# A change to a kernel

A Trainium2 kernel in Tile. Each change is traced through the code before it is run; then its result is given, and at the end why.

## The inputs

From the reference program:

~~~python
D_MODEL = 1024
BATCH = 1
SEQ = 512
DEPTH = 2
N_A_LAYERS = DEPTH // 2
N_B_LAYERS = DEPTH - N_A_LAYERS
CONV_WIDTH = 3
D_FF = 2816
N_HEADS = 8
QK_NOPE_DIM = 128
QK_ROPE_DIM = 64
V_HEAD_DIM = 128
Q_LORA_RANK = 512
KV_LORA_RANK = 256
ROPE_THETA = 10000.0
RMS_EPS = 1e-6
Q_BLOCK = 128
kernel_name = "yoco_shortconv_mla_convffn_trunk"
_drawn_inputs = setup_inputs
def setup_inputs(seed: int = 0) -> dict:
    key = jax.random.key(seed)
    ks = jax.random.split(key, 24)
    f32 = jnp.float32
    def w(k, shape, fan_in):
        return jax.random.normal(k, shape, f32) * (fan_in ** -0.5)
    def gain(k, shape):
        return 1.0 + 0.02 * jax.random.normal(k, shape, f32)
    return {
        "x": jax.random.normal(ks[0], (BATCH, SEQ, D_MODEL), f32),
        "a_mix_norm": gain(ks[1], (N_A_LAYERS, D_MODEL)),
        "a_w_in": w(ks[2], (N_A_LAYERS, D_MODEL, 3 * D_MODEL), D_MODEL),
        "a_conv": w(ks[3], (N_A_LAYERS, CONV_WIDTH, D_MODEL), CONV_WIDTH),
        "a_w_out": w(ks[4], (N_A_LAYERS, D_MODEL, D_MODEL), D_MODEL),
        "b_mix_norm": gain(ks[5], (N_B_LAYERS, D_MODEL)),
        "b_w_dq": w(ks[6], (N_B_LAYERS, D_MODEL, Q_LORA_RANK), D_MODEL),
        "b_q_norm": gain(ks[7], (N_B_LAYERS, Q_LORA_RANK)),
        "b_w_uq": w(ks[8], (N_B_LAYERS, Q_LORA_RANK, N_HEADS * (QK_NOPE_DIM + QK_ROPE_DIM)), Q_LORA_RANK),
        "b_w_o": w(ks[9], (N_B_LAYERS, N_HEADS * V_HEAD_DIM, D_MODEL), N_HEADS * V_HEAD_DIM),
        "kv_in_norm": gain(ks[10], (D_MODEL,)),
        "w_dkv": w(ks[11], (D_MODEL, KV_LORA_RANK + QK_ROPE_DIM), D_MODEL),
        "kv_norm": gain(ks[12], (KV_LORA_RANK,)),
        "w_ukv": w(ks[13], (KV_LORA_RANK, N_HEADS * (QK_NOPE_DIM + V_HEAD_DIM)), KV_LORA_RANK),
        "ffn_norm": gain(ks[14], (DEPTH, D_MODEL)),
        "ffn_w_up": w(ks[15], (DEPTH, D_MODEL, 2 * D_FF), D_MODEL),
        "ffn_conv": w(ks[16], (DEPTH, CONV_WIDTH, 2 * D_FF), CONV_WIDTH),
        "ffn_w_down": w(ks[17], (DEPTH, D_FF, D_MODEL), D_FF),
        "final_norm": gain(ks[18], (D_MODEL,)),
    }
def setup_inputs(seed=0):
    import zlib
    import numpy as np
    out = dict(_drawn_inputs(seed))
    spreads = {}
    factors = {'b_mix_norm': 8.0,
     'b_q_norm': 8.0,
     'kv_in_norm': 8.0,
     'kv_norm': 8.0,
     'ffn_norm': 3.442,
     'final_norm': 2.9}
    for name, (base, spread) in spreads.items():
        noise = np.random.default_rng([zlib.crc32(name.encode()), seed]).standard_normal(out[name].shape)
        drawn = base * np.exp(spread * noise) if base else spread * noise
        out[name] = __import__('jax').numpy.asarray(drawn.astype(out[name].dtype))
    for name, factor in factors.items():
        out[name] = (out[name] * factor).astype(out[name].dtype)
    return out
~~~

## The kernel

This version passes the check below. Parts that the changes do not touch are left out, as marked.

~~~python
from contextlib import ExitStack
import numpy as np
import concourse.bass as bass
import concourse.tile as tile
from concourse import mybir
from concourse.masks import make_identity
from concourse._compat import with_exitstack
F32 = mybir.dt.float32
F32R = mybir.dt.float32r
AF = mybir.ActivationFunctionType
ALU = mybir.AluOpType
AX = mybir.AxisListType
P = 128
T = 512
D = 1024
KD = D // P
DFF = 2816
NFF = DFF // P
FFN = [("p", 0), ("p", 1), ("p", 2), ("p", 3), ("Q", 4), ("Q", 6), ("D", 0, 0, 2), ("p", 8), ("Q", 9), ("Q", 11),
       ("p", 13), ("Q", 14), ("D", 1, 0, 2), ("Q", 16), ("p", 18), ("Q", 19), ("D", 2, 0, 1), ("p", 21),
       ("D", 2, 1, 2), ("D", 3, 0, 2)]
PARTS = [(0, 6), (6, 14), (14, 18), (18, 22)]
HID = 8
POOL = {"W11", "W12", "S1", "W22", "S3"}
NH = 8
EPS = 1e-6
SCALE = 192 ** -0.5
CB = 8
NEG = -3.0e38
G_MIX, G_FFN, G_KV, G_B, G_Q, G_C = 0, 8, 24, 32, 40, 44
C_A = 46
C_F = C_A + 24
NV = C_F + 2 * 3 * 2 * NFF
ORDER = [("v", 0), ("v", 1), ("r", 0), ("p", 0), ("r", 1), ("p", 1)]
for _h in range(NH):
# ... lines 36 to 43 left out
    ORDER += {3: [("w", 0, 0, 4)], 4: [("w", 0, 4, 8)], 5: [("w", 1, 0, 4)], 6: [("w", 2, 0, 4)],
              7: [("w", 2, 6, 8)]}.get(_h, [])
ORDER += [("a", 7), ("w", 3, 0, 8)]
def slots():
    out, open_ = [], None
    for what, *a in FFN:
        if what == "Q":
            out.append(("P1", a[0]))
            if open_ is not None:
                out += [("P4", open_), ("P3", open_), ("P6", a[0]), ("P2", a[0]), ("P5", a[0]), ("P7", a[0])]
            else:
                out += [("P2", a[0]), ("P6", a[0]), ("P5", a[0]), ("P7", a[0])]
            open_ = a[0]
        else:
            out.append((what, *a))
            if open_ is not None:
                out += [("P4", open_), ("P3", open_)]
                open_ = None
    return out
PROD = {"P1": ("W11", "B", True, 0), "P2": ("W12", "A", True, 2), "P6": ("S2", "B", False, 6),
        "P5": ("S1", "C", True, 4), "P7": ("S3", "B", False, 5), "P4": ("W22", "B", False, 7),
        "P3": ("S4", "C", False, 3)}
class Plan:
    def __init__(self):
        self.kinds, self.loads, self.part, self.open, self.j = [], [], [], 0, None
    def plain(self, blocks):
        for b in blocks:
            self.part.append(b)
            if len(self.part) == CB:
                self.kinds.append(("plain", []))
                self.loads.append(self.part)
                self.part = []
    def cols(self, name, m, ks):
        self.plain((name, k, m) for k in ks)
    def prod(self, p, name, j):
        assert not self.part
        kind = PROD[p][0]
        new = {"W11": ["11", "21"] + ["22"] * (not self.open), "W12": ["12"],
               "W22": ["22"] * (self.open > 1)}.get(kind, [])
        self.open += {"W11": 1, "S4": -1}.get(kind, 0)
        self.kinds.append((kind, new))
        j = {"W22": self.j}.get(kind, j)
        self.j = j
        for r in new:
            row, half = int(r[0]) - 1, int(r[1]) - 1
            self.loads.append([(name, 2 * i + half, row * NFF + j + s) for s in range(2) for i in range(KD // 2)])
def plan():
# ... lines 91 to 97 left out
    for m in range(KD):
        p.cols("wout", m, range(KD))
    def ffn(layer):
        for what, j, *h in slots():
            if what == "p":
                p.cols(f"up{layer}", j, range(KD))
                p.cols(f"up{layer}", NFF + j, range(KD))
            elif what == "D":
                for half in range(*h):
                    if layer == 0:
                        for m in range(4 * half, 4 * half + 4):
                            p.cols("dn0", m, range(*PARTS[j]))
                    else:
                        for k in range(*PARTS[j]):
                            p.plain(("dn1", k, 4 * half + c) for c in range(4))
            else:
                p.prod(what, f"up{layer}", j)
    ffn(0)
    for k in range(KD):
        p.plain(("wd", k, m) for m in range(3))
# ... lines 118 to 133 left out
    assert not p.part
    return p
class Weights:
    def __init__(self, nc, pool, src, prefetch):
        self.nc, self.pool, self.src = nc, pool, src
        self.kinds = plan().kinds
        self.n = len(self.kinds)
        self.raw, self.ready, self.done, self.pos, self.prefetch = 0, [], 0, 0, prefetch
        self.first, self.groups, self.extra = [], [], None
    def tile(self, tag, d, pool=None, bufs=3):
        return (pool or self.pool).tile([P, CB * P], d, tag=tag, name=f"{tag}{self.raw}_{len(self.ready)}", bufs=bufs)
    def load(self, t, a=0, z=CB):
        s = slice(a * P, z * P)
        self.nc.sync.dma_start(t[:, s], self.src[self.raw][:, s])
        if z == CB:
            self.raw += 1
        return t
    def raw_tile(self):
        return self.tile("wraw", F32)
    def spare(self, role):
        return self.tile("x" + role, F32, self.extra, 1)
    def split(self, raw, a=0, z=CB, engine=None):
        if a == 0:
            self.ready.append((self.tile("whi", F32R), self.tile("wlo", F32R)))
        hi, lo = (t[:, a * P:z * P] for t in self.ready[-1])
        raw = raw[:, a * P:z * P]
        self.nc.scalar.activation(hi, raw, AF.Copy)
        (engine or self.nc.vector).tensor_tensor(lo, raw, hi, op=ALU.subtract)
    def prepare(self):
        c = len(self.ready)
        (kind, new), V, G = self.kinds[c], self.nc.vector, self.nc.gpsimd
        e = G if kind in POOL or c in POOL else V
        if kind == "W11":
            self.groups.append({})
        g = self.groups[0 if kind in ("W22", "S4") else -1] if self.groups else None
        if kind != "W22":
            for r in new:
                g[r] = self.load(self.raw_tile() if r == "11" else self.spare(r))
        if kind == "plain":
            raw = self.first.pop(0) if self.first else self.load(self.raw_tile())
        elif kind == "S2":
            g["s3"], g["s2"] = self.spare("s3"), self.spare("s2")
            V.tensor_tensor(g["s3"], g["11"], g["21"], op=ALU.add)
            V.tensor_tensor(g["s2"], g["s3"], g["22"], op=ALU.add)
            raw = g["s2"]
        elif kind == "S1":
            raw = g["21"]
            self.sum(raw, g["22"])
        elif kind == "S3":
            raw = g["s3"]
        elif kind == "S4":
            raw = g["s2"]
            self.sum(raw, g["12"])
            self.groups.pop(0)
        else:
            raw = g[kind[1:]]
        self.split(raw, engine=e)
        if kind == "W22":
            for r in new:
                self.groups[-1][r] = self.load(self.spare(r))
    def sum(self, a, b):
        self.nc.vector.tensor_tensor(a, a, b, op=ALU.add)
    def ahead(self):
        while len(self.ready) < min(self.n, self.done + 1 + self.prefetch):
            self.prepare()
    def take(self, n=1):
        o = self.pos
        assert o + n <= CB and self.kinds[self.done][0] == "plain"
        self.ahead()
        hi, lo = self.ready[self.done]
        self.pos += n
        if self.pos == CB:
            self.pos, self.done = 0, self.done + 1
        return hi[:, o * P:(o + n) * P], lo[:, o * P:(o + n) * P]
    def chunk(self, kind):
        assert self.pos == 0 and self.kinds[self.done][0] == kind
        self.ahead()
        self.done += 1
        return self.ready[self.done - 1]
@with_exitstack
def trunk(ctx: ExitStack, tc: tile.TileContext, xT, wst, pvec, tabs, sign, gfin, out):
    nc = tc.nc
    V, S, G, PE = nc.vector, nc.scalar, nc.gpsimd, nc.tensor
    def open_(name, side):
        p = tc.tile_pool(name=name, bufs=1, side=side, reuse_waits="tile")
        return p, p.__enter__()
    def close(p):
        p[0].__exit__(None, None, None)
    cp = ctx.enter_context(tc.tile_pool(name="cp", bufs=1, side="left"))
    wp = ctx.enter_context(tc.tile_pool(name="wp", bufs=1, side="left"))
    ap_ = ctx.enter_context(tc.tile_pool(name="ap", bufs=1, side="left"))
    pp = ctx.enter_context(tc.tile_pool(name="pp", bufs=4, space=bass.MemoryType.PSUM))
    uid = [0]
    def nm(s):
        uid[0] += 1
        return f"{s}_{uid[0]}"
    turn_ = [0]
    def bank(tag=None):
        if tag is None:
            turn_[0] ^= 1
            tag = f"p{turn_[0]}"
        return pp.tile([P, T], F32, tag=tag, name=nm("ps"), bufs=4)
    W = Weights(nc, wp, wst, 2)
    pv = cp.tile([P, NV], F32, name="pv")
    G.dma_start(pv[:, :G_FFN], pvec[:, :G_FFN])
    ident = cp.tile([P, P], F32, name="ident")
    make_identity(nc, ident)
    ones_f = cp.tile([P, P], F32, name="ones_f")
    nc.gpsimd.memset(ones_f, 1.0)
    ones = cp.tile([P, P], F32R, name="ones")
    V.tensor_copy(ones, ones_f)
    S.activation(ones_f, ones_f, AF.Copy)
    def col(c):
        return pv[:, c:c + 1]
    def mm3(ps, w, a, start, stop):
        (wh, wl), (ah, al) = w, a
        PE.matmul(ps, wh, ah, start=start, stop=False)
        PE.matmul(ps, wh, al, start=False, stop=False)
        PE.matmul(ps, wl, ah, start=False, stop=stop)
    def gemm(slabs, mid=None, tag=None):
        ps = bank(tag)
        n = len(slabs)
        for i, a in enumerate(slabs):
            if mid and i == n // 2:
                mid()
            mm3(ps, W.take(), a, i == 0, i == n - 1)
        return ps
    def pair(pool, tag, bufs):
        return (pool.tile([P, T], F32R, tag=tag + "H", name=nm(tag + "H"), bufs=bufs),
                pool.tile([P, T], F32R, tag=tag + "L", name=nm(tag + "L"), bufs=bufs))
    def split(pool, tag, bufs, src, gain=None):
        hi, lo = pair(pool, tag, bufs)
        if gain is None:
            S.activation(hi, src, AF.Copy)
            V.tensor_tensor(lo, src, hi, op=ALU.subtract)
        else:
            S.activation(hi, src, AF.Copy, scale=gain)
            V.scalar_tensor_tensor(lo, src, gain, hi, op0=ALU.mult, op1=ALU.subtract)
        return hi, lo
    class Norm:
        def __init__(self):
            self.acc = ap_.tile([P, T], F32, tag="acc", name=nm("acc"), bufs=1)
            self.n = 0
        def add(self, src):
            if self.n == 0:
                S.activation(self.acc, src, AF.Square)
            else:
                sq = ap_.tile([P, T], F32, tag="sq", name=nm("sq"), bufs=2)
                S.activation(sq, src, AF.Square)
                V.tensor_tensor(self.acc, self.acc, sq, op=ALU.add)
            self.n += 1
        def sums(self, tag=None):
            hi, lo = (ap_.tile([P, T], F32R, tag="sq", name=nm("na"), bufs=2) for _ in range(2))
            S.activation(hi, self.acc, AF.Copy)
            V.tensor_tensor(lo, self.acc, hi, op=ALU.subtract)
            ps = bank(tag)
            PE.matmul(ps, ones, hi, start=True, stop=False)
            PE.matmul(ps, ones, lo, start=False, stop=True)
            c = ap_.tile([P, 16], F32, tag="nc", name=nm("nc"), bufs=2)
            d = ap_.tile([P, T], F32, tag="sq", name=nm("nd"), bufs=2)
            for b in range(4):
                bs = slice(b * P, b * P + P)
                V.tensor_tensor_reduce(out=d[:, bs], in0=ps[:, bs], in1=ident, scale=1.0, scalar=0.0,
                                       op0=ALU.mult, op1=ALU.add, accum_out=c[:, b:b + 1])
            v, t, r, e = (c[:, 4 * i:4 * i + 4] for i in range(4))
            V.tensor_scalar(v, v, 1.0 / (self.n * P), EPS, op0=ALU.mult, op1=ALU.add)
            S.activation(t, v, AF.Sqrt)
            V.reciprocal(r, t)
            V.tensor_tensor(t, v, r, op=ALU.mult)
            V.tensor_tensor(t, t, r, op=ALU.mult)
            V.tensor_scalar(t, t, -0.5, 1.5, op0=ALU.mult, op1=ALU.add)
            V.tensor_tensor(r, r, t, op=ALU.mult)
            rh = ap_.tile([P, 4], F32R, tag="nh", name=nm("nh"), bufs=2)
            S.activation(rh, r, AF.Copy)
            V.tensor_tensor(e, r, rh, op=ALU.subtract)
            self.d, self.r = [], ap_.tile([P, T], F32, tag="rstd", name=nm("rstd"), bufs=2)
            for x in (rh.bitcast(F32), e):
                d = ap_.tile([P, T], F32R, tag="sq", name=nm("nd"), bufs=2)
                for b in range(4):
                    V.tensor_scalar(d[:, b * P:b * P + P], ident, x[:, b:b + 1], None, op0=ALU.mult)
                self.d.append(d)
        def spread(self, tag=None):
            ps = bank(tag)
            for i, d in enumerate(self.d):
                PE.matmul(ps, ones, d, start=i == 0, stop=i == 1)
            S.activation(self.r, ps, AF.Copy)
    def conv(pool, tag, src, c, step, bufs=2):
        o = pool.tile([P, T], F32, tag=tag, name=nm(tag), bufs=bufs)
        S.activation(o, src, AF.Copy, scale=col(c + 2 * step))
        V.scalar_tensor_tensor(o[:, 1:], src[:, :T - 1], col(c + step), o[:, 1:], op0=ALU.mult, op1=ALU.add)
        V.scalar_tensor_tensor(o[:, 2:], src[:, :T - 2], col(c), o[:, 2:], op0=ALU.mult, op1=ALU.add)
        return o
    def scaled(pool, tag, ps, r, bufs=2):
        o = pool.tile([P, T], F32, tag=tag, name=nm(tag), bufs=bufs)
        V.tensor_tensor(o, ps, r, op=ALU.mult)
        return o
    def start_x(xp):
        return [tuple(xp.tile([P, 8 * 256], F32R, tag="x" + t, name=nm("x" + t), bufs=KD // 2) for t in "HL")
                for _ in range(KD // 2)]
    def slab(x, k, c):
        hi, lo = (t[:, (k % 2) * T:(k % 2) * T + T] for t in x[k // 2])
        S.activation(hi, h[k], AF.Copy, scale=col(c + k))
        V.scalar_tensor_tensor(lo, h[k], col(c + k), hi, op0=ALU.mult, op1=ALU.subtract)
        return hi, lo
    def ffn(fp, layer, x, rstd, down, between=None):
        c0, q = G_FFN + layer * KD, 256
        hid, pend, acc, first = {}, [], {}, []
        hg = [tuple(t[:, (k % 2) * T:(k % 2) * T + T] for t in x[k // 2]) for k in range(KD)]
        def work(n):
            for _ in range(min(n, len(pend))):
                pend.pop(0)()
        def sums(i):
            v, w = (fp.tile([P, 4 * q], F32, tag="xs", name=nm("xs"), bufs=3) for _ in range(2))
            for k in (2 * i, 2 * i + 1):
                S.activation(v[:, (k % 2) * T:(k % 2) * T + T], h[k], AF.Copy, scale=col(c0 + k))
            x11, x12, x21, x22 = (v[:, b * q:b * q + q] for b in range(4))
            t1, t3, n2, t4 = (w[:, b * q:b * q + q] for b in range(4))
            V.tensor_tensor(t1, x11, x12, op=ALU.subtract)
            V.tensor_tensor(t3, x22, x12, op=ALU.subtract)
            V.scalar_tensor_tensor(n2, t1, -1.0, x22, op0=ALU.mult, op1=ALU.subtract)
            V.scalar_tensor_tensor(t4, n2, -1.0, x21, op0=ALU.mult, op1=ALU.subtract)
            hi, lo = (t[:, 4 * q:] for t in x[i])
            S.activation(hi, w, AF.Copy)
            V.tensor_tensor(lo, w, hi, op=ALU.subtract)
        def tail(j, g, u):
            def conv1(src, n):
                c = C_F + layer * 6 * NFF + n * NFF + j
                o = bank("p1")
                S.activation(o, src, AF.Copy, scale=col(c + 4 * NFF))
                V.scalar_tensor_tensor(o[:, 1:], src[:, :T - 1], col(c + 2 * NFF), o[:, 1:], op0=ALU.mult, op1=ALU.add)
                V.scalar_tensor_tensor(o[:, 2:], src[:, :T - 2], col(c), o[:, 2:], op0=ALU.mult, op1=ALU.add)
                return o
            def one():
                sg = fp.tile([P, T], F32, tag="sg", name=nm("sg"), bufs=1)
                S.activation(sg, conv1(g, 0), AF.Silu)
                cell.append(sg)
            def two():
                o = conv1(u, 1)
                V.tensor_tensor(o, o, cell[0], op=ALU.mult)
                hid[j] = split(fp, "hid", HID, o)
            cell = []
            pend.extend([one, two])
        def pair(j, pss):
            xs = fp.tile([P, 2, T], F32, tag="xs", name=nm("xs"), bufs=3)
            for n in range(2):
                V.tensor_tensor(xs[:, n], pss[n], rstd[0], op=ALU.mult)
            tail(j, xs[:, 0], xs[:, 1])
# ... lines 381 to 393 left out
        def after(p, j):
            a = acc[j]
            def keep(tag):
                a[tag] = fp.tile([P, T], F32, tag=tag, name=nm(tag), bufs=2 if tag == "kb" else 1)
                S.activation(a[tag], a["B"], AF.Copy)
            def out(n, half, src, sign):
                o = a["x"][n][:, :, half * q:half * q + q]
                r = rstd[0]
                r = bass.AP(r.tensor, r.offset + half * q, [r.ap[0], [0, 2], [1, q]])
                src = src.rearrange("p (s t) -> p s t", s=2)
                if sign > 0:
                    V.tensor_tensor(o, src, r, op=ALU.mult)
                else:
                    V.scalar_tensor_tensor(o, src, -1.0, r, op0=ALU.mult, op1=ALU.mult)
            def add(b, tag):
                t = fp.tile([P, T], F32, tag="ct", name=nm("ct"), bufs=1)
                V.tensor_tensor(t, a[b], a[tag], op=ALU.add)
                return t
            if p == "P1":
                keep("ka")
            elif p == "P6":
                keep("kb")
            elif p == "P2":
                a["x"] = [fp.tile([P, 2, T], F32, tag="xs", name=nm("xs"), bufs=3) for _ in range(2)]
                out(0, 0, add("A", "ka"), 1)
            elif p == "P7":
                keep("kc")
                out(1, 1, add("C", "kc"), -1)
            elif p == "P4":
                out(1, 0, a["B"], -1)
            elif p == "P3":
                out(0, 1, add("C", "kb"), 1)
                for s in range(2):
                    tail(j + s, a["x"][0][:, s], a["x"][1][:, s])
        for what, j, *hs in slots():
            if what == "p":
                mid = (lambda: norm.sums("p0")) if rstd[0] is None and first else None
                pss = [gemm(hg, mid, "p1")]
                work(1)
                pss.append(gemm(hg, None, "p1"))
                if rstd[0] is None and not first:
                    first.append((j, pss))
                    continue
                if mid:
                    norm.spread("p0")
                    rstd[0] = norm.r
                    pair(*first[0])
                    pend.extend(lambda i=i: sums(i) for i in range(KD // 2))
                pair(j, pss)
                if between and j in (2, 3):
                    pend.append(lambda n=j - 2: between(n))
                work(2)
            elif what == "D":
                for half in range(*hs):
                    for _ in down(j, half, hid):
                        work(1)
            else:
                product(what, j)
                after(what, j)
                work(1)
        work(len(pend))
    h, hg = [], []
    norm = Norm()
    hp = open_("hg0", "left")
    def load_x(n):
        for _ in range(n):
            t = ap_.tile([P, T], F32, tag="h", name=nm("h"), bufs=KD)
            nc.sync.dma_start(t, xT[len(h)])
            h.append(t)
    def split_x(n):
        for _ in range(n):
            hg.append(split(hp[1], "hg", KD, h[len(hg)], col(G_MIX + len(hg))))
# ... lines 466 to 485 left out
    split_x(2)
    W.split(w0[2])
    split_x(3)
    fpp = open_("f0", "right")
    fp = fpp[1]
    rstd = None
    ys = []
    def mix(m, pc, ph, pb):
        cn = scaled(fp, "gn0", pc, rstd)
        hn = scaled(fp, "gn1", ph, rstd)
        V.tensor_tensor(cn, cn, hn, op=ALU.mult)
        cc = conv(fp, "gc0", cn, C_A + m, KD)
        bn = scaled(fp, "gc1", pb, rstd)
        V.tensor_tensor(bn, bn, cc, op=ALU.mult)
        ys.append(split(fp, "hid", KD, bn))
    for m in range(KD):
# ... lines 502 to 510 left out
        pss = [(gemm(hg, norm.sums if m == 1 else None), gemm(hg), gemm(hg))]
        if m == 1:
            norm.spread()
            rstd = norm.r
            pss.insert(0, first)
        for i, (pc, ph, pb) in enumerate(pss, m + 1 - len(pss)):
            mix(i, pc, ph, pb)
    close(hp)
    xp = open_("x0", "left")
    W.extra = xp[1]
    norm, x = Norm(), start_x(xp[1])
    for m in range(KD):
        ps = gemm(ys)
        V.tensor_tensor(h[m], ps, h[m], op=ALU.add)
        slab(x, m, G_FFN)
        norm.add(h[m])
    close(fpp)
    fpp = open_("f1", "right")
    hp, hg = [], []
    def down0(part, half, hid):
        nonlocal norm
        if part == 3 and half == 0:
            close(xp)
            hp.append(open_("hg1", "left"))
            norm = Norm()
        for m in range(4 * half, 4 * half + 4):
            ps = gemm([hid[j] for j in range(*PARTS[part])])
            V.tensor_tensor(h[m], ps, h[m], op=ALU.add)
            if part == 3:
                hg.append(split(hp[0][1], "hg", KD, h[m], col(G_KV + m)))
                norm.add(h[m])
            yield
    ffn(fpp[1], 0, x, [None], down0)
    close(fpp)
    hp = hp[0]
    ao = open_("ao", "right")
    aa = open_("at", "right")
    at = aa[1]
    if True:
        mask = at.tile([P, T], F32, name="mask")
        ct = at.tile([P, 2, T], F32, name="ct")
        sg = at.tile([P, 1], F32, name="sg")
# ... lines 553 to 567 left out
        hg = hb
        cn, norm = [], Norm()
# ... lines 570 to 573 left out
        ks = at.tile([P, T], F32, tag="tm", name="ks", bufs=5)
# ... lines 575 to 593 left out
        vs, kro = {}, []
        def values(half):
            wv = [W.take(4) for _ in range(2)]
            for tb in range(4):
# ... lines 598 to 613 left out
        def rope(half):
            pa, pb = gemm(ql), gemm(ql, None if half else normq.spread)
            a, b = (scaled(at, "tm", ps, normq.r, 5) for ps in (pa, pb))
            t, u = (at.tile([P, T], F32, tag="tm", name=nm("rp"), bufs=5) for _ in range(2))
# ... lines 618 to 624 left out
            for i in range(4):
                q = at.tile([P, T], F32R, tag="qr", name=nm("qr"), bufs=NH)
# ... lines 627 to 629 left out
        qk, es, pts, os_, sums = {}, {}, {}, {}, {}
# ... lines 631 to 635 left out
        def scores(hd):
            kn, qn = qk.pop(hd)
            for i in range(4):
# ... lines 639 to 646 left out
                e = at.tile([P, n], F32, tag=f"e{i}", name=nm("e"), bufs=1)
                st = at.tile([P, 4], F32, tag="st", name=nm("st"), bufs=4)
# ... lines 649 to 655 left out
        def turn(hd):
            pts[hd] = pt = [at.tile([P, 1664], F32R, tag=f"pt{i}", name=nm("pt"), bufs=1) for i in range(2)]
# ... lines 658 to 676 left out
        norm = Norm()
# ... lines 678 to 693 left out
    fpp = open_("f2", "right")
    fp = fpp[1]
    if True:
        fin, r = [], {}
        ss = [ap_.tile([P, 8], F32, name=f"ss{tb}") for tb in range(4)]
        def residual(half):
            tp = [bank() for _ in range(4)]
            for tb in range(4):
                for k in range(4):
                    PE.transpose(tp[tb][:, k * P:k * P + P], h[4 * half + k][:, tb * P:tb * P + P], ident)
            for tb in range(4):
                r[tb, half] = ap_.tile([P, T], F32, tag="h", name=nm("r"), bufs=KD)
                S.activation(r[tb, half], tp[tb], AF.Copy)
        def store(tb):
            for i in range(2):
                x, c, gf = r[tb, i], ss[tb][:, 7:8], fin[0]
                if i == 0 or tb == 2:
                    S.activation(x, x, AF.Copy, scale=c)
                else:
                    V.scalar_tensor_tensor(x, x, c, gf[:, T:], op0=ALU.mult, op1=ALU.mult)
                nc.sync.dma_start(out[tb * P:tb * P + P, i * T:i * T + T], x)
        def down1(part, half, hid):
            ks = list(range(*PARTS[part]))
            n, end = len(ks), part == len(PARTS) - 1
            if end and half == 0:
                close(xp)
                fin.extend([open_("fin", "left")])
                fin.insert(0, fin[0][1].tile([P, D], F32, name="gf"))
                nc.sync.dma_start(fin[0], gfin.partition_broadcast(P))
            gf, last = fin[0] if fin else None, end and half == 1
            ws = [None] * n
            cuts = [[(0, T)]] * 4
            if last:
                cuts = cuts[:3] + [[(0, T // 2), (T // 2, T)]]
            ps = [[bank() for _ in c] for c in cuts]
            def step(tb, k, i):
                a, z = cuts[tb][i]
                (wh, wl), (ah, al) = (x[:, a:z] for x in ws[k]), (x[:, tb * P:tb * P + P] for x in hid[ks[k]])
                o = ps[tb][i][:, :z - a]
                PE.matmul(o, ah, wh, start=k == 0, stop=False)
                PE.matmul(o, ah, wl, start=False, stop=False)
                PE.matmul(o, al, wh, start=False, stop=k == n - 1)
            nk = 0 if last else n
            for k in range(nk):
                ws[k] = W.take(4)
                for tb in range(4):
                    for i in range(len(cuts[tb])):
                        step(tb, k, i)
                yield
            for k in range(nk, n):
                ws[k] = W.take(4)
            for tb in range(4):
                x, c = r[tb, half], [ss[tb][:, i:i + 1] for i in range(8)]
                for i, (a, z) in enumerate(cuts[tb]):
                    for k in range(nk, n):
                        step(tb, k, i)
                    V.tensor_tensor(x[:, a:z], ps[tb][i][:, :z - a], x[:, a:z], op=ALU.add)
                    if end:
                        sq = ap_.tile([P, T], F32, tag="sq", name=nm("sq"), bufs=2)
                        if len(cuts[tb]) == 1:
                            S.activation(sq[:, a:z], x[:, a:z], AF.Square, accum_out=c[half + i])
                        else:
                            V.tensor_tensor_reduce(out=sq[:, a:z], in0=x[:, a:z], in1=x[:, a:z], scale=1.0,
                                                   scalar=0.0, op0=ALU.mult, op1=ALU.add, accum_out=c[half + i])
                if end and half == 0:
                    V.tensor_tensor(x, x, gf[:, :T], op=ALU.mult)
                    V.tensor_scalar(c[3], c[0], 1.0 / D, EPS, op0=ALU.mult, op1=ALU.add)
                if last:
                    for i in range(len(cuts[tb])):
                        V.scalar_tensor_tensor(c[3], c[1 + i], 1.0 / D, c[3], op0=ALU.mult, op1=ALU.add)
                    S.activation(c[4], c[3], AF.Sqrt)
                    V.reciprocal(c[5], c[4])
                    V.scalar_tensor_tensor(c[6], c[5], c[5], c[3], op0=ALU.mult, op1=ALU.mult)
                    V.tensor_scalar(c[6], c[6], -0.5, 1.5, op0=ALU.mult, op1=ALU.add)
                    V.tensor_tensor(c[7], c[5], c[6], op=ALU.mult)
                    if tb == 2:
                        G.tensor_tensor(x, x, gf[:, T:], op=ALU.mult)
                    store(tb)
            yield
        ffn(fp, 1, x, [None], down1, residual)
    close(fpp)
    close(fin[1])
    assert W.done == W.n
def _blocks(w):
    k, m = w.shape
    return w.reshape(k // P, P, m // P, P).transpose(0, 2, 1, 3)
# ... lines 780 to 792 left out
    loads = plan().loads
# ... lines 794 to 799 left out
    def c(v):
        return np.asarray(v).reshape(-1, P).T
# ... lines 802 to 805 left out
def _tables():
# ... lines 807 to 812 left out
    return np.stack([np.tile(c, (4, 1)), np.tile(s, (4, 1)), mask]).astype(f)
def kernel(**inputs):
# ... lines 815 to 826 left out
    args = [nc.dram_tensor(k, a.shape, F32, kind="ExternalInput").ap() for k, a in arrays.items()]
    args.append(nc.dram_tensor("out", (T, D), F32, kind="ExternalOutput").ap())
# ... lines 829 to 833 left out
~~~

## The check

Each version is built for the chip and then run in the instruction-level simulator with its race detector on. The run must end, and the outputs must be finite and agree with the reference within bounds. A version can fail by a data race, a semaphore race, a deadlock, NaN or inf, wrong values, a read of memory that it has not written, or a refusal by the build. The simulator fills memory that was never written with NaN and refuses most reads of bytes that still belong to an earlier tile. Tile gives a tile its slot at its first write; tiles of one tag take their slots in the order in which the code first writes them, while other ready work may be reordered; a deadlock over slots is found when the kernel is built. The race detector takes semaphore waits and drains, with what follows from them, as order. Queue order serves between TensorE's matmuls and transposes, except in the row-tile case below; on another engine it does not order a compute instruction's write after an earlier compute instruction's read, whatever the distance. It also counts as data races, when nothing orders them, two engines on one PSUM bank and 32-partition quadrant, reads included; two matmuls from different row tiles of one tiling mode into one bank and quadrant; and two Pool instructions in which different Q7 cores both read or both write the same 16 partitions, the cores being counted from each operand's start partition. A wait on an engine's compute instruction covers its earlier compute instructions. Most reads of SBUF or PSUM bytes last written under another tensor's name are refused, padding included.

## Change 1, to the kernel above

~~~diff
--- before.py
+++ after.py
@@ -14,14 +14,17 @@
 T = 512
 D = 1024
 KD = D // P
+Q = T // 2
 DFF = 2816
 NFF = DFF // P
-FFN = [("p", 0), ("p", 1), ("p", 2), ("p", 3), ("Q", 4), ("Q", 6), ("D", 0, 0, 2), ("p", 8), ("Q", 9), ("Q", 11),
-       ("p", 13), ("Q", 14), ("D", 1, 0, 2), ("Q", 16), ("p", 18), ("Q", 19), ("D", 2, 0, 1), ("p", 21),
-       ("D", 2, 1, 2), ("D", 3, 0, 2)]
-PARTS = [(0, 6), (6, 14), (14, 18), (18, 22)]
+PARTS = [(0, 4), (4, 8), (8, 12), (12, 16), (16, 22)]
 HID = 8
-POOL = {"W11", "W12", "S1", "W22", "S3"}
+FFN = [[("p", 0), ("p", 1), ("Q", 2)], [("p", 0), ("p", 1), ("p", 2), ("p", 3)]]
+for _l in range(2):
+    FFN[_l] += [("Q", 4 + 2 * _i, _i // 2, 4 * (_i % 2), 4 * (_i % 2) + 4) for _i in range(7)]
+    FFN[_l] += [("Q", 18), ("p", 20), ("p", 21), ("D", 3, 4, 8)]
+FFN[0] += [("E", 4)]
+FFN[1] += [("R", 0), ("R", 1), ("E", 4)]
 NH = 8
 EPS = 1e-6
 SCALE = 192 ** -0.5
@@ -44,28 +47,23 @@
     ORDER += {3: [("w", 0, 0, 4)], 4: [("w", 0, 4, 8)], 5: [("w", 1, 0, 4)], 6: [("w", 2, 0, 4)],
               7: [("w", 2, 6, 8)]}.get(_h, [])
 ORDER += [("a", 7), ("w", 3, 0, 8)]
-def slots():
-    out, open_ = [], None
-    for what, *a in FFN:
+def slots(layer):
+    out = []
+    for what, *a in FFN[layer]:
         if what == "Q":
-            out.append(("P1", a[0]))
-            if open_ is not None:
-                out += [("P4", open_), ("P3", open_), ("P6", a[0]), ("P2", a[0]), ("P5", a[0]), ("P7", a[0])]
-            else:
-                out += [("P2", a[0]), ("P6", a[0]), ("P5", a[0]), ("P7", a[0])]
-            open_ = a[0]
+            out += [(p, a[0]) for p in ("P1", "P2", "P6", "P5", "P7")]
+            if len(a) > 1:
+                out.append(("D", *a[1:]))
+            out += [("P4", a[0]), ("P3", a[0])]
         else:
             out.append((what, *a))
-            if open_ is not None:
-                out += [("P4", open_), ("P3", open_)]
-                open_ = None
     return out
 PROD = {"P1": ("W11", "B", True, 0), "P2": ("W12", "A", True, 2), "P6": ("S2", "B", False, 6),
         "P5": ("S1", "C", True, 4), "P7": ("S3", "B", False, 5), "P4": ("W22", "B", False, 7),
         "P3": ("S4", "C", False, 3)}
 class Plan:
     def __init__(self):
-        self.kinds, self.loads, self.part, self.open, self.j = [], [], [], 0, None
+        self.kinds, self.loads, self.part = [], [], []
     def plain(self, blocks):
         for b in blocks:
             self.part.append(b)
@@ -78,12 +76,8 @@
     def prod(self, p, name, j):
         assert not self.part
         kind = PROD[p][0]
-        new = {"W11": ["11", "21"] + ["22"] * (not self.open), "W12": ["12"],
-               "W22": ["22"] * (self.open > 1)}.get(kind, [])
-        self.open += {"W11": 1, "S4": -1}.get(kind, 0)
+        new = {"W11": ["11", "21", "22"], "W12": ["12"]}.get(kind, [])
         self.kinds.append((kind, new))
-        j = {"W22": self.j}.get(kind, j)
-        self.j = j
         for r in new:
             row, half = int(r[0]) - 1, int(r[1]) - 1
             self.loads.append([(name, 2 * i + half, row * NFF + j + s) for s in range(2) for i in range(KD // 2)])
@@ -98,19 +92,18 @@
     for m in range(KD):
         p.cols("wout", m, range(KD))
     def ffn(layer):
-        for what, j, *h in slots():
+        for what, j, *h in slots(layer):
             if what == "p":
                 p.cols(f"up{layer}", j, range(KD))
                 p.cols(f"up{layer}", NFF + j, range(KD))
-            elif what == "D":
-                for half in range(*h):
-                    if layer == 0:
-                        for m in range(4 * half, 4 * half + 4):
-                            p.cols("dn0", m, range(*PARTS[j]))
-                    else:
-                        for k in range(*PARTS[j]):
-                            p.plain(("dn1", k, 4 * half + c) for c in range(4))
-            else:
+            elif what == "D" or what == "E" and layer == 0:
+                for m in range(*(h or (0, KD))):
+                    p.cols(f"dn{layer}", m, range(*PARTS[j]))
+            elif what == "E":
+                for half in range(2):
+                    for k in range(*PARTS[j]):
+                        p.plain(("dn1", k, 4 * half + c) for c in range(4))
+            elif what != "R":
                 p.prod(what, f"up{layer}", j)
     ffn(0)
     for k in range(KD):
@@ -139,60 +132,56 @@
         self.kinds = plan().kinds
         self.n = len(self.kinds)
         self.raw, self.ready, self.done, self.pos, self.prefetch = 0, [], 0, 0, prefetch
-        self.first, self.groups, self.extra = [], [], None
+        self.first, self.group, self.extra = [], {}, None
     def tile(self, tag, d, pool=None, bufs=3):
         return (pool or self.pool).tile([P, CB * P], d, tag=tag, name=f"{tag}{self.raw}_{len(self.ready)}", bufs=bufs)
     def load(self, t, a=0, z=CB):
         s = slice(a * P, z * P)
-        self.nc.sync.dma_start(t[:, s], self.src[self.raw][:, s])
+        self.nc.sync.dma_start(t[:, s].bitcast(F32), self.src[self.raw][:, s])
         if z == CB:
             self.raw += 1
         return t
     def raw_tile(self):
-        return self.tile("wraw", F32)
+        return self.tile("wraw", F32R, None, 5)
     def spare(self, role):
-        return self.tile("x" + role, F32, self.extra, 1)
-    def split(self, raw, a=0, z=CB, engine=None):
+        return self.tile("x" + role, F32R, self.extra, 1)
+    def split(self, raw, a=0, z=CB, keep=False):
         if a == 0:
-            self.ready.append((self.tile("whi", F32R), self.tile("wlo", F32R)))
+            self.ready.append((self.tile("whi", F32R, None, 4), self.tile("wlo", F32R, self.extra, 3) if keep else raw))
         hi, lo = (t[:, a * P:z * P] for t in self.ready[-1])
-        raw = raw[:, a * P:z * P]
+        raw = raw[:, a * P:z * P].bitcast(F32)
         self.nc.scalar.activation(hi, raw, AF.Copy)
-        (engine or self.nc.vector).tensor_tensor(lo, raw, hi, op=ALU.subtract)
+        self.nc.vector.tensor_tensor(lo, raw, hi, op=ALU.subtract)
     def prepare(self):
         c = len(self.ready)
-        (kind, new), V, G = self.kinds[c], self.nc.vector, self.nc.gpsimd
-        e = G if kind in POOL or c in POOL else V
-        if kind == "W11":
-            self.groups.append({})
-        g = self.groups[0 if kind in ("W22", "S4") else -1] if self.groups else None
-        if kind != "W22":
-            for r in new:
-                g[r] = self.load(self.raw_tile() if r == "11" else self.spare(r))
+        (kind, new), g = self.kinds[c], self.group
+        for r in new:
+            g[r] = self.load(self.raw_tile() if r == "11" else self.spare(r))
         if kind == "plain":
             raw = self.first.pop(0) if self.first else self.load(self.raw_tile())
+        elif kind == "W11":
+            g["s3"] = self.spare("s3")
+            self.add(g["s3"], g["11"], g["21"])
+            raw = g["11"]
         elif kind == "S2":
-            g["s3"], g["s2"] = self.spare("s3"), self.spare("s2")
-            V.tensor_tensor(g["s3"], g["11"], g["21"], op=ALU.add)
-            V.tensor_tensor(g["s2"], g["s3"], g["22"], op=ALU.add)
+            g["s2"] = self.spare("s2")
+            self.add(g["s2"], g["s3"], g["22"])
             raw = g["s2"]
         elif kind == "S1":
             raw = g["21"]
-            self.sum(raw, g["22"])
+            self.add_to(raw, g["22"])
         elif kind == "S3":
             raw = g["s3"]
         elif kind == "S4":
             raw = g["s2"]
-            self.sum(raw, g["12"])
-            self.groups.pop(0)
+            self.add_to(raw, g["12"])
         else:
             raw = g[kind[1:]]
-        self.split(raw, engine=e)
-        if kind == "W22":
-            for r in new:
-                self.groups[-1][r] = self.load(self.spare(r))
-    def sum(self, a, b):
-        self.nc.vector.tensor_tensor(a, a, b, op=ALU.add)
+        self.split(raw, keep=kind in ("W12", "S2", "W22", "S4"))
+    def add(self, o, a, b):
+        self.nc.vector.tensor_tensor(*(t.bitcast(F32) for t in (o, a, b)), op=ALU.add)
+    def add_to(self, a, b):
+        self.nc.gpsimd.dma_start(a.bitcast(F32), b.bitcast(F32), accum_op=ALU.add)
     def ahead(self):
         while len(self.ready) < min(self.n, self.done + 1 + self.prefetch):
             self.prepare()
@@ -233,7 +222,7 @@
             turn_[0] ^= 1
             tag = f"p{turn_[0]}"
         return pp.tile([P, T], F32, tag=tag, name=nm("ps"), bufs=4)
-    W = Weights(nc, wp, wst, 2)
+    W = Weights(nc, wp, wst, 3)
     pv = cp.tile([P, NV], F32, name="pv")
     G.dma_start(pv[:, :G_FFN], pvec[:, :G_FFN])
     ident = cp.tile([P, P], F32, name="ident")
@@ -335,26 +324,36 @@
         S.activation(hi, h[k], AF.Copy, scale=col(c + k))
         V.scalar_tensor_tensor(lo, h[k], col(c + k), hi, op0=ALU.mult, op1=ALU.subtract)
         return hi, lo
-    def ffn(fp, layer, x, rstd, down, between=None):
-        c0, q = G_FFN + layer * KD, 256
+    def xsums(x, i, c0):
+        q = Q
+        v, w = (W.spare(t).bitcast(F32) for t in (("s3", "s2"), ("12", "22"))[i % 2])
+        for k in (2 * i, 2 * i + 1):
+            S.activation(v[:, (k % 2) * T:(k % 2) * T + T], h[k], AF.Copy, scale=col(c0 + k))
+        x11, x12, x21, x22 = (v[:, b * q:b * q + q] for b in range(4))
+        t1, t3, n2, t4 = (w[:, b * q:b * q + q] for b in range(4))
+        V.tensor_tensor(t1, x11, x12, op=ALU.subtract)
+        V.tensor_tensor(t3, x22, x12, op=ALU.subtract)
+        V.scalar_tensor_tensor(n2, t1, -1.0, x22, op0=ALU.mult, op1=ALU.subtract)
+        V.scalar_tensor_tensor(t4, n2, -1.0, x21, op0=ALU.mult, op1=ALU.subtract)
+        hi, lo = (t[:, 4 * q:] for t in x[i])
+        S.activation(hi, w, AF.Copy)
+        V.tensor_tensor(lo, w, hi, op=ALU.subtract)
+    fin, r = [], {}
+    def residual(half):
+        tp = [bank() for _ in range(4)]
+        for tb in range(4):
+            for k in range(4):
+                PE.transpose(tp[tb][:, k * P:k * P + P], h[4 * half + k][:, tb * P:tb * P + P], ident)
+        for tb in range(4):
+            r[tb, half] = ap_.tile([P, T], F32, tag="h", name=nm("r"), bufs=KD)
+            S.activation(r[tb, half], tp[tb], AF.Copy)
+    def ffn(fp, layer, x, rstd, last, late=()):
+        q = Q
         hid, pend, acc, first = {}, [], {}, []
         hg = [tuple(t[:, (k % 2) * T:(k % 2) * T + T] for t in x[k // 2]) for k in range(KD)]
         def work(n):
             for _ in range(min(n, len(pend))):
                 pend.pop(0)()
-        def sums(i):
-            v, w = (fp.tile([P, 4 * q], F32, tag="xs", name=nm("xs"), bufs=3) for _ in range(2))
-            for k in (2 * i, 2 * i + 1):
-                S.activation(v[:, (k % 2) * T:(k % 2) * T + T], h[k], AF.Copy, scale=col(c0 + k))
-            x11, x12, x21, x22 = (v[:, b * q:b * q + q] for b in range(4))
-            t1, t3, n2, t4 = (w[:, b * q:b * q + q] for b in range(4))
-            V.tensor_tensor(t1, x11, x12, op=ALU.subtract)
-            V.tensor_tensor(t3, x22, x12, op=ALU.subtract)
-            V.scalar_tensor_tensor(n2, t1, -1.0, x22, op0=ALU.mult, op1=ALU.subtract)
-            V.scalar_tensor_tensor(t4, n2, -1.0, x21, op0=ALU.mult, op1=ALU.subtract)
-            hi, lo = (t[:, 4 * q:] for t in x[i])
-            S.activation(hi, w, AF.Copy)
-            V.tensor_tensor(lo, w, hi, op=ALU.subtract)
         def tail(j, g, u):
             def conv1(src, n):
                 c = C_F + layer * 6 * NFF + n * NFF + j
@@ -393,60 +392,70 @@
                     PE.matmul(o, wl[:, w], ah, start=False, stop=z, skip_group_check=True)
         def after(p, j):
             a = acc[j]
-            def keep(tag):
-                a[tag] = fp.tile([P, T], F32, tag=tag, name=nm(tag), bufs=2 if tag == "kb" else 1)
-                S.activation(a[tag], a["B"], AF.Copy)
-            def out(n, half, src, sign):
-                o = a["x"][n][:, :, half * q:half * q + q]
-                r = rstd[0]
+            def room(n):
+                a[n] = fp.tile([P, 2, T], F32, tag="xs", name=nm("xs"), bufs=3)
+            def part(n, half):
+                return a[n][:, :, half * q:half * q + q]
+            def bank_(b):
+                return a[b].rearrange("p (s t) -> p s t", s=2)
+            def keep(n, half):
+                S.activation(part(n, half), bank_("B"), AF.Copy)
+            def out(n, half, sign, b=None):
+                o, r = part(n, half), rstd[0]
                 r = bass.AP(r.tensor, r.offset + half * q, [r.ap[0], [0, 2], [1, q]])
-                src = src.rearrange("p (s t) -> p s t", s=2)
+                if b:
+                    V.tensor_tensor(o, bank_(b), o, op=ALU.add)
                 if sign > 0:
-                    V.tensor_tensor(o, src, r, op=ALU.mult)
+                    V.tensor_tensor(o, o, r, op=ALU.mult)
                 else:
-                    V.scalar_tensor_tensor(o, src, -1.0, r, op0=ALU.mult, op1=ALU.mult)
-            def add(b, tag):
-                t = fp.tile([P, T], F32, tag="ct", name=nm("ct"), bufs=1)
-                V.tensor_tensor(t, a[b], a[tag], op=ALU.add)
-                return t
+                    V.scalar_tensor_tensor(o, o if b else bank_("B"), -1.0, r, op0=ALU.mult, op1=ALU.mult)
             if p == "P1":
-                keep("ka")
+                room("g")
+                keep("g", 0)
             elif p == "P6":
-                keep("kb")
-            elif p == "P2":
-                a["x"] = [fp.tile([P, 2, T], F32, tag="xs", name=nm("xs"), bufs=3) for _ in range(2)]
-                out(0, 0, add("A", "ka"), 1)
+                keep("g", 1)
             elif p == "P7":
-                keep("kc")
-                out(1, 1, add("C", "kc"), -1)
+                work(len(pend))
+                room("u")
+                keep("u", 1)
+                out("g", 0, 1, "A")
+                out("u", 1, -1, "C")
             elif p == "P4":
-                out(1, 0, a["B"], -1)
+                out("u", 0, -1)
             elif p == "P3":
-                out(0, 1, add("C", "kb"), 1)
+                out("g", 1, 1, "C")
                 for s in range(2):
-                    tail(j + s, a["x"][0][:, s], a["x"][1][:, s])
-        for what, j, *hs in slots():
+                    tail(j + s, a["g"][:, s], a["u"][:, s])
+        def step(part, m):
+            ps = gemm([hid[j] for j in range(*PARTS[part])], None, "p1")
+            V.tensor_tensor(h[m], ps, h[m], op=ALU.add)
+        for what, j, *hs in slots(layer):
             if what == "p":
-                mid = (lambda: norm.sums("p0")) if rstd[0] is None and first else None
-                pss = [gemm(hg, mid, "p1")]
+                none = rstd[0] is None
+                tag = "p0" if none and not first else "p1"
+                pss = [gemm(hg, (lambda: norm.sums("p0")) if none and first else None, tag)]
                 work(1)
-                pss.append(gemm(hg, None, "p1"))
-                if rstd[0] is None and not first:
+                pss.append(gemm(hg, None, tag))
+                if none and not first:
                     first.append((j, pss))
                     continue
-                if mid:
+                if none:
                     norm.spread("p0")
                     rstd[0] = norm.r
                     pair(*first[0])
-                    pend.extend(lambda i=i: sums(i) for i in range(KD // 2))
+                    pend.extend(late)
+                work(1 if late and j < 4 else len(pend))
                 pair(j, pss)
-                if between and j in (2, 3):
-                    pend.append(lambda n=j - 2: between(n))
-                work(2)
+                work(1)
             elif what == "D":
-                for half in range(*hs):
-                    for _ in down(j, half, hid):
-                        work(1)
+                for m in range(*hs):
+                    step(j, m)
+                    work(1)
+            elif what == "E":
+                last(j, hid, work)
+            elif what == "R":
+                work(len(pend))
+                residual(j)
             else:
                 product(what, j)
                 after(what, j)
@@ -486,8 +495,8 @@
     split_x(2)
     W.split(w0[2])
     split_x(3)
-    fpp = open_("f0", "right")
-    fp = fpp[1]
+    fpp, fm = open_("f0", "right"), open_("fm", "right")
+    fp = fm[1]
     rstd = None
     ys = []
     def mix(m, pc, ph, pb):
@@ -497,7 +506,7 @@
         cc = conv(fp, "gc0", cn, C_A + m, KD)
         bn = scaled(fp, "gc1", pb, rstd)
         V.tensor_tensor(bn, bn, cc, op=ALU.mult)
-        ys.append(split(fp, "hid", KD, bn))
+        ys.append(split(fpp[1], "hid", KD, bn))
     for m in range(KD):
         if m == 0:
             pc, ph, pb = (bank() for _ in range(3))
@@ -515,6 +524,7 @@
             pss.insert(0, first)
         for i, (pc, ph, pb) in enumerate(pss, m + 1 - len(pss)):
             mix(i, pc, ph, pb)
+    close(fm)
     close(hp)
     xp = open_("x0", "left")
     W.extra = xp[1]
@@ -524,23 +534,25 @@
         V.tensor_tensor(h[m], ps, h[m], op=ALU.add)
         slab(x, m, G_FFN)
         norm.add(h[m])
+        if m % 2:
+            xsums(x, m // 2, G_FFN)
     close(fpp)
     fpp = open_("f1", "right")
     hp, hg = [], []
-    def down0(part, half, hid):
+    def last0(part, hid, work):
         nonlocal norm
-        if part == 3 and half == 0:
-            close(xp)
-            hp.append(open_("hg1", "left"))
-            norm = Norm()
-        for m in range(4 * half, 4 * half + 4):
-            ps = gemm([hid[j] for j in range(*PARTS[part])])
+        work(1)
+        close(xp)
+        hp.append(open_("hg1", "left"))
+        norm = Norm()
+        for m in range(KD):
+            if m == 1:
+                work(4)
+            ps = gemm([hid[j] for j in range(*PARTS[part])], None, "p0")
             V.tensor_tensor(h[m], ps, h[m], op=ALU.add)
-            if part == 3:
-                hg.append(split(hp[0][1], "hg", KD, h[m], col(G_KV + m)))
-                norm.add(h[m])
-            yield
-    ffn(fpp[1], 0, x, [None], down0)
+            hg.append(split(hp[0][1], "hg", KD, h[m], col(G_KV + m)))
+            norm.add(h[m])
+    ffn(fpp[1], 0, x, [None], last0)
     close(fpp)
     hp = hp[0]
     ao = open_("ao", "right")
@@ -694,16 +706,7 @@
     fpp = open_("f2", "right")
     fp = fpp[1]
     if True:
-        fin, r = [], {}
         ss = [ap_.tile([P, 8], F32, name=f"ss{tb}") for tb in range(4)]
-        def residual(half):
-            tp = [bank() for _ in range(4)]
-            for tb in range(4):
-                for k in range(4):
-                    PE.transpose(tp[tb][:, k * P:k * P + P], h[4 * half + k][:, tb * P:tb * P + P], ident)
-            for tb in range(4):
-                r[tb, half] = ap_.tile([P, T], F32, tag="h", name=nm("r"), bufs=KD)
-                S.activation(r[tb, half], tp[tb], AF.Copy)
         def store(tb):
             for i in range(2):
                 x, c, gf = r[tb, i], ss[tb][:, 7:8], fin[0]
@@ -712,15 +715,17 @@
                 else:
                     V.scalar_tensor_tensor(x, x, c, gf[:, T:], op0=ALU.mult, op1=ALU.mult)
                 nc.sync.dma_start(out[tb * P:tb * P + P, i * T:i * T + T], x)
+        def last1(part, hid, work):
+            work(99)
+            close(xp)
+            fin.extend([open_("fin", "left")])
+            fin.insert(0, fin[0][1].tile([P, D], F32, name="gf"))
+            nc.sync.dma_start(fin[0], gfin.partition_broadcast(P))
+            for half in range(2):
+                down1(part, half, hid)
         def down1(part, half, hid):
             ks = list(range(*PARTS[part]))
-            n, end = len(ks), part == len(PARTS) - 1
-            if end and half == 0:
-                close(xp)
-                fin.extend([open_("fin", "left")])
-                fin.insert(0, fin[0][1].tile([P, D], F32, name="gf"))
-                nc.sync.dma_start(fin[0], gfin.partition_broadcast(P))
-            gf, last = fin[0] if fin else None, end and half == 1
+            n, gf, last = len(ks), fin[0], half == 1
             ws = [None] * n
             cuts = [[(0, T)]] * 4
             if last:
@@ -739,7 +744,6 @@
                 for tb in range(4):
                     for i in range(len(cuts[tb])):
                         step(tb, k, i)
-                yield
             for k in range(nk, n):
                 ws[k] = W.take(4)
             for tb in range(4):
@@ -748,14 +752,14 @@
                     for k in range(nk, n):
                         step(tb, k, i)
                     V.tensor_tensor(x[:, a:z], ps[tb][i][:, :z - a], x[:, a:z], op=ALU.add)
-                    if end:
+                    if True:
                         sq = ap_.tile([P, T], F32, tag="sq", name=nm("sq"), bufs=2)
                         if len(cuts[tb]) == 1:
                             S.activation(sq[:, a:z], x[:, a:z], AF.Square, accum_out=c[half + i])
                         else:
                             V.tensor_tensor_reduce(out=sq[:, a:z], in0=x[:, a:z], in1=x[:, a:z], scale=1.0,
                                                    scalar=0.0, op0=ALU.mult, op1=ALU.add, accum_out=c[half + i])
-                if end and half == 0:
+                if half == 0:
                     V.tensor_tensor(x, x, gf[:, :T], op=ALU.mult)
                     V.tensor_scalar(c[3], c[0], 1.0 / D, EPS, op0=ALU.mult, op1=ALU.add)
                 if last:
@@ -769,8 +773,7 @@
                     if tb == 2:
                         G.tensor_tensor(x, x, gf[:, T:], op=ALU.mult)
                     store(tb)
-            yield
-        ffn(fp, 1, x, [None], down1, residual)
+        ffn(fp, 1, x, [None], last1, [lambda i=i: xsums(x, i, G_FFN + KD) for i in range(KD // 2)])
     close(fpp)
     close(fin[1])
     assert W.done == W.n
~~~

### Trace

1. The hunks in order.
- Constants: `Q = T // 2`, new `PARTS`, and an `FFN` list per layer with entries "D", "E" and "R".
- `slots(layer)`: P1, P2, P6, P5, P7, an optional D, P4, P3. Product groups no longer overlap.
- `Plan`: every W11 loads 11, 21 and 22; D blocks go by column.
- `Weights`: `wraw` 5 slots, `whi` 4, `wlo` 3 in `extra`; the low part is otherwise written in place; S1 and S4 use an accumulating DMA; prefetch is 3.
- `xsums`: moved out of `ffn`, scratch now from `W.spare` (tags xs3, xs2, x12, x22, one slot each).
- `ffn`: "xs" tiles hold the kept parts, tag "p0" serves early gemms, `late` replaces the inner `sums`.
- Pools: "fm" is split off "f0"; `last0` and `last1` replace the final downs.

2. Is each in-place split safe? W11 runs `self.add(g["s3"], g["11"], g["21"])` before raw 11 is overwritten. g["12"] and g["22"] are kept; S4 reads 12 later, and S1 reads 22 before W22's split. S2 keeps s2, which S4 extends. S1 destroys 21 and S3 destroys s3, after their last reads as sums. The values hold.

3. Is `accum_op=ALU.add` on `nc.gpsimd` legal? The Trainium skill's DMA page ties accumulation during DMA to the GpSimd software path and warns that another access to the same bytes must be kept apart by a semaphore wait. Source and destination are both viewed as F32, so there is no cast. The writer and readers are tracked through tiles x21, x22, xs2 and x12, for which Tile issues the waits.

4. Space during an ffn, in bytes. x: 8 x 8192 = 65536; spares: 5 x 4096 = 20480; wlo: 12288; together 98304. f: hid 32768, xs 12288, sg 2048; together 47104. wp: 9 x 4096 = 36864. ap, from the printed tiles: h 16384, acc 2048, sq 4096, rstd 4096, small tiles about 320; together 26944. cp: about 2880. The total is 212096 against about 208 KiB. The printed tiles fit with about 700 bytes left; left-out lines could add some, and nothing can be said of those.

5. Hid slots, 8 deep. D0 high runs inside Q6, before hid 8 is produced. D1 high runs in Q10, before hid 12. D2 high runs in Q14, before hid 16. Hid 20 reuses the slot of hid 12, whose last readers are the D(3,4,8) matmuls, issued later in code. Does that close a cycle? The waiting split holds one "p1" bank of four. D3's gemms need hid 12 to 15 and a "p1" bank, none of which hid 20 produces, so they can proceed and free it.

6. Do later weight tiles block on earlier ones in layer 0? In Q2, `chunk("S3")` calls `ahead` up to index 4 + 3 = 7, the next W11. Its new s3 tile waits for the P7 matmuls, which come later in code. Those need only tiles prepared already, so other ready work continues.

7. `xsums` in layer 0. It runs in the wout loop at m = 1, 3, 5, 7. With wout chunks 0..7, p0 at 8, 9, p1 at 10, 11 and W11 at 12, W11 is prepared when `done` is 9, after all four calls. In tag order the scratch tiles xs3, xs2, x12, x22 come before the weights. This layer closes.

8. Now layer 1, where the calls sit in `late`. Chunks counted from the layer's start: p0 is 0, 1; p1 is 2, 3; p2 is 4, 5; p3 is 6, 7; W11 of Q4 is 8. `while len(self.ready) < min(self.n, self.done + 1 + self.prefetch)` at `done` = 5 gives 9, so index 8 is prepared at the first take of p2's second gemm. When do the sums run relative to that?

9. The pending list by hand. p0 ends in `continue` with nothing pending. In p1, after the second gemm, `pair(*first[0])` adds one0, two0, and `pend.extend(late)` adds X0 to X3. `work(1 if late and j < 4 else len(pend))` pops one0. `pair(j, pss)` adds one1, two1, and `work(1)` pops two0. What remains is X0, X1, X2, X3, one1, two1.
In p2: gemm of chunk 4, then `work(1)` runs X0 (xs3, xs2). The gemm of chunk 5 prepares W11, which writes x21 and x22 by load and xs3 by `self.add`. Then `work(1)` runs X1 (x12, x22), and the last `work(1)` runs X2 (xs3, xs2).
So X1's x22 tile follows weight tile x22, and X2's xs3 tile follows weight tile xs3.

10. Does the slot of xs3 ever come free for X2? There is one slot, and both calls use `self.extra`. The weight xs3 tile is read by S2's add, then becomes the low operand of S3 through `raw` in `split` (S3 has keep false). Its last readers are P7's matmuls. `PROD["P7"]` carries block 5, and `x[i][:, 4*q:]` holds t1, t3, n2, t4 as blocks 4 to 7; block 5 is t3. The contraction runs over all of D, thus over x[2] too. The body of `product` is partly left out, but its operand index and its weight kind are in the printed table.
x[2]'s t3 is written by X2 only, and X2 starts with `S.activation(v[...])` into the xs3 tile. X2 therefore waits for release of weight xs3, that waits for P7, and P7 waits for X2.

11. Could reordering rescue it? Tiles of one tag are first written in code order, so X2's scratch cannot take the slot before the weight tile. The x22 case tightens the same knot. X1 waits for W22's split, at index 8 + 7 = 15 counting the two D chunks. Tiles of tag `whi` are first written in code order, so that split comes after W12's (index 9), whose load into x12 follows X1's x12 scratch. X1 reads that scratch while it writes its x22 tile. Both cycles are independent of timing.

12. Remaining places. In layer 1, residual(0) and residual(1) come after D(3,4,8), when h is complete for parts 0 to 3, and `work(len(pend))` drains first. In `last1`, `close(xp)` comes after the last product and plain chunks no longer use `extra`. `fm` closes before "f0", in stack order. `last0` fills hid 20 and 21 before the E gemms that read them. No earlier refusal appears in these lines.

13. Weighing. The small space margin and left-out lines leave some chance of a refusal for space. The one-slot cycle between X2's scratch, the weight tile xs3 and P7 holds on every schedule and is met when the kernel is built. The forecast is a deadlock over slots in the second layer's ffn.

Verdict before the run: it deadlocks (chance of passing: 6 in 100).

### Result

The version deadlocked.

~~~text
DeadlockException: Deadlock detected!
Tile x21138_167_7462 (needed by I-7463, InstDMACopy from kernel.py::140) is waiting for a slot of tag 'x21' of pool 'x1' (bufs=1); all of that tag's slots are held by x21132_158_7097.
Tile x12134_159_7154 (needed by I-7155, InstDMACopy from kernel.py::140) is waiting for a slot of tag 'x12' of pool 'x1' (bufs=1); all of that tag's slots are held by x12134_159_7130.
Tile x22134_159_7131 (needed by I-7134, InstTensorTensor from kernel.py::334) is waiting for a slot of tag 'x22' of pool 'x1' (bufs=1); all of that tag's slots are held by x22133_158_7099.
Tile xs3134_159_7143 (needed by I-7145, InstActivation from kernel.py::331) is waiting for a slot of tag 'xs3' of pool 'x1' (bufs=1); all of that tag's slots are held by xs3134_158_7101.
Tile wraw143_176_7778 (needed by I-7779, InstDMACopy from kernel.py::140) is waiting for a slot of tag 'wraw' of pool 'wp' (bufs=5); all of that tag's slots are held by wraw135_163_7317, wraw136_164_7354, wraw137_167_7460, wraw141_172_7641, wraw142_173_7681.
If the tiles on a line above must be live at the same time, raise bufs= for their tag or give some of them another tag.
  line 832, in kernel: with tile.TileContext(nc) as tc:
~~~

## Trying a fix

Steps 9 to 11 found this. Tile xs3134_159_7143 is X2's scratch behind weight tile xs3134_158_7101; x22134_159_7131 is X1's behind x22133_158_7099. All four `xsums` calls must precede W11's preparation, so `late` is to run in p1, not through `pend`.

~~~diff
--- before.py
+++ after.py
@@ -444,5 +444,6 @@
                     rstd[0] = norm.r
                     pair(*first[0])
-                    pend.extend(late)
+                    for f in late:
+                        f()
                 work(1 if late and j < 4 else len(pend))
                 pair(j, pss)
~~~

In p1 the last `take` stands at chunk 3 and prepares up to index 6, so W11 at 8 is written after all scratch. The sums need finished `h` and their scratch tiles, no PSUM bank. Space is unchanged. With four entries fewer in `pend`, "xs" tiles are released earlier in code. The later group pattern already got through layer 0. What remains is the unproven end of layer 1, a race around the accumulating DMAs, or values. A pass is more likely than not. Chance of passing: 76 in 100.

The patched version was refused by the build.

~~~text
DOES NOT COMPILE: [INTERNAL_ERROR] [NCC_INLA001] Unhandled exception with message: === BIR verification failed ===
Reason: Instruction output is consumed by FP32r matmult I-191 but is not rounded to FP32r
Instruction: I-113
Opcode: DMACopy
Instruction Source: (DMACopy: I-113)Source Kernel "kernel:"File "kernel.py",line 140
Output index: 0
Argument AP:
Access Pattern: [[1024,128],[1,384]]
Offset: 0
Memory Location: {wraw0_0_108}@SB<0,19392>(128x4096)#Internal DebugInfo: <wraw0_0_108||[128, 1024]>
[cut]
~~~

### A second try, on top of the first

The slot deadlock is gone; another fault that it hid now shows. The verifier names I-113, the DMA at line 140 in `load`, which writes columns 0 to 383 of wraw0_0_108 as F32 through `bitcast(F32)`. I-191, an FP32r matmul, reads that tile. Change 1 made this with `else raw` in `split`: the low part overwrites the raw tile, which so has an unrounded writer too. The later rounded `tensor_tensor` evidently does not satisfy the verifier. The same slip is in x21 (load) and xs3 (`self.add`), low operands of S1 and S3. The repair needs a `wlo` tile with rounded writers only, for every kind. Casting in the load would not mend the sums. Nine 4096-byte slots in wp, as 3 `wraw`, 3 `whi` and 3 `wlo`, keep its printed size in every phase.

~~~diff
--- before.py
+++ after.py
@@ -143,10 +143,10 @@
         return t
     def raw_tile(self):
-        return self.tile("wraw", F32R, None, 5)
+        return self.tile("wraw", F32R)
     def spare(self, role):
         return self.tile("x" + role, F32R, self.extra, 1)
-    def split(self, raw, a=0, z=CB, keep=False):
+    def split(self, raw, a=0, z=CB):
         if a == 0:
-            self.ready.append((self.tile("whi", F32R, None, 4), self.tile("wlo", F32R, self.extra, 3) if keep else raw))
+            self.ready.append((self.tile("whi", F32R), self.tile("wlo", F32R)))
         hi, lo = (t[:, a * P:z * P] for t in self.ready[-1])
         raw = raw[:, a * P:z * P].bitcast(F32)
@@ -178,5 +178,5 @@
         else:
             raw = g[kind[1:]]
-        self.split(raw, keep=kind in ("W12", "S2", "W22", "S4"))
+        self.split(raw)
     def add(self, o, a, b):
         self.nc.vector.tensor_tensor(*(t.bitcast(F32) for t in (o, a, b)), op=ALU.add)
~~~

Each weight operand of a matmul is now written only as F32R, while loads and sums stay in tiles that no matmul reads. wp stays at 36864 bytes and the x pools lose 12288. With prefetch 3 and three slots, the fourth chunk waits for the oldest chunk's matmuls, which do not need it; the final half of `down1` holds exactly three chunks. The accumulating DMAs, the race check and the values are still untested, so some doubt remains. Chance of passing: 77 in 100.

The patched version passed the check.

The run confirms the two patches together, in the simulator and not on a chip; no run tested the second without the first. They cure both faults. They give up the in-place low part, the fourth `whi` slot and two of five `wraw` slots, so prefetch 3 is left with three high slots. "All four `xsums` calls must precede" holds only while they borrow the weight tags; separate scratch tags would also break the cycle.

## Why change 1 failed

Two rules decide the case. The first is the check's: tiles of one tag are first written in code order, so with one slot a deferred call cannot pass a weight tile that was prepared earlier in the code. Before the change the scratch of `sums` came from "xs", a tag that no weight tile used, so prefetch could not close such a cycle.

The second comes from the build's message in the tries: what an FP32r matmul reads may not be loaded from a kernel input unrounded, through an F32 view. Here the verifier objected to the plain DMA although `tensor_tensor` writes the low part over the same columns afterwards. Before the change, `split` wrote high and low parts to `whi` and `wlo`, both F32R, and loads and sums went to F32 tiles that no matmul read. The patched version separates them again, with the raw tiles only labelled F32R.

On a chip. The build stops while the instructions are being ordered, so no program exists and nothing reaches a chip.

The trace in hindsight. The forecast of a deadlock was right, and steps 9 to 11 decided it. The names agree: W11 at 158 from a layer start of 150, X1 and X2 created at 159, the next W11 at 167, which is index 17.

One step is false. Step 12 says "`last0` fills hid 20 and 21": hid 20 is split in p21's first `work(1)`, and hid 21 in the first `work(1)` of D(3,4,8), both before `last0`.

Step 2 asked of the in-place split only whether the values hold. It did not ask who else writes a matmul's operand, and there the first try's build was refused. The byte sum of 212096 and the about 700 left recount correctly for the printed tiles. The first try kept those sizes and its build reached the verifier, so space was likely no obstacle. Step 10 read the block numbers from `PROD`, with part of `product` left out.

To carry over. When scratch tiles borrow one-slot tags that prefetched weights also use, count at which `take` the prefetch first claims each tag. Then check that no deferred call asks for the tag after that claim while the weight's last reader needs, directly or through other waits, what the call writes. When a matmul operand is made in place, list every writer of its tile: for an FP32r matmul an unrounded load from a kernel input or an unrounded VectorE sum there is refused, even if a rounded write follows.
